# A change to a kernel

A Trainium2 kernel in raw Bass. Each change is traced through the code before it is run; then its result is given, and at the end why.

## The inputs

From the reference program:

~~~python
D_MODEL = 1024
BATCH = 1
SEQ = 1024
DEPTH = 1
GLA_HEADS = 4
GLA_DK = D_MODEL // 16
GLA_DV = D_MODEL // 8
GLA_RANK = 16
GLA_GATE_NORM = 16.0
ML_HEADS = 4
ML_DK = D_MODEL // 16
ML_DV = D_MODEL // 8
ML_CONV = 4
S5_GROUP = 16
S5_WIDTH = D_MODEL // 2
S5_GROUPS = S5_WIDTH // S5_GROUP
S5_STATE = 64
S5_DT_MIN = 0.001
S5_DT_MAX = 0.1
CHUNK = 64
FFN_HIDDEN = ((8 * D_MODEL + 767) // 768) * 256
N_BRANCH = 3
RMS_EPS = 1e-6
IN_SIZES = (
    GLA_HEADS * GLA_DK,
    GLA_HEADS * GLA_DK,
    GLA_HEADS * GLA_DV,
    GLA_RANK,
    GLA_HEADS * GLA_DV,
    ML_HEADS * ML_DK,
    ML_HEADS * ML_DK,
    ML_HEADS * ML_DV,
    ML_HEADS,
    ML_HEADS,
    ML_HEADS * ML_DV,
    S5_WIDTH,
    N_BRANCH * D_MODEL,
)
IN_DIM = sum(IN_SIZES)
DEPTH_2 = 2
MEM_LEN = 256
HEAD_DIM = 64
N_MIX_HEADS = D_MODEL // HEAD_DIM
N_MEM_HEADS = 4
N_TOK_HEADS = N_MIX_HEADS - N_MEM_HEADS
TOK_WIDTH = N_TOK_HEADS * HEAD_DIM
MEM_WIDTH = N_MEM_HEADS * HEAD_DIM
Q_LORA = 384
def setup_inputs(seed=0):
    out = dict(first_inputs(seed))
    for name, value in second_inputs(seed + 1).items():
        if name != "x":
            out[name + "_2"] = value
    return out
def setup_inputs(seed=0):
    import zlib
    import numpy as np
    out = dict(_drawn_inputs(seed))
    spreads = {}
    factors = {'ml_conv_b': 6.677,
     'ml_i_b': 7.322,
     's5_lam_re': 200.0,
     's5_glu_b': 8.0,
     'branch_gate_b': 8.0,
     'mla_q_norm_2': 8.0,
     'mla_kv_norm_2': 8.0,
     'lru_conv_b_2': 20.096,
     'lru_b_rgate_2': 64.0,
     'lru_b_igate_2': 56.961,
     'ln_g_2': 40.268,
     'ln_b_2': 21.52}
    for name, (base, spread) in spreads.items():
        noise = np.random.default_rng([zlib.crc32(name.encode()), seed]).standard_normal(out[name].shape)
        drawn = base * np.exp(spread * noise) if base else spread * noise
        out[name] = jnp.asarray(drawn.astype(out[name].dtype))
    for name, factor in factors.items():
        out[name] = (out[name] * factor).astype(out[name].dtype)
    return out
~~~

## The kernel

This version passes the check below. Parts that the changes do not touch are left out, as marked.

~~~python
import math
from contextlib import ExitStack
import numpy as np
import concourse.bass as bass
from concourse import mybir
F32 = mybir.dt.float32
F32R = mybir.dt.float32r
I32 = mybir.dt.int32
ACT = mybir.ActivationFunctionType
ALU = mybir.AluOpType
AX = mybir.AxisListType
P = 128
D = 1024
T = 1024
DT = D // P
HALF = 512
CH = T // P
# ... lines 18 to 23 left out
HEADS = 4
DK = 64
# ... lines 26 to 36 left out
VEC = {}
def _columns():
    at = 0
# ... lines 40 to 49 left out
CONST = {}
def _constants():
    at = 0
# ... lines 53 to 60 left out
        self.sem, self.n = sem, 0
class Link:
    def __init__(self, eng, count):
        self.eng, self.count, self.k, self.i, self.per = eng, count, 0, None, 0
    def loop(self, i, per):
        self.i, self.per, self.k = i, per, 0
# ... lines 67 to 73 left out
    def close(self, iters=1):
        if self.i is not None:
            assert self.k == self.per, (self.k, self.per)
        self.count.n += self.k * iters
def build(nc, a):
    ctx = ExitStack()
    with ctx:
        names = {}
        spans = []
        def sb_in(scope, name, shape, dt=F32, high=False):
# ... lines 84 to 97 left out
        def split_in(scope, name, n, cols=T, high=False):
            return tuple(sb_in(scope, f"{name}_{part}", [P, n, cols], F32R, high) for part in ("hi", "lo"))
        def sem(name):
            return Count(ctx.enter_context(nc.semaphore(name)))
        ps = ctx.enter_context(nc.psum_tensor("ps", [P, 8, HALF], F32))
        pair = [ps[:, 2 * p:2 * p + 2, :].rearrange("p a n -> p (a n)") for p in range(4)]
# ... lines 104 to 111 left out
        def V(name, j=0, n=1):
            at = VEC[name][0]
            return vec[:, at + j:at + j + n]
        def C(name, lo=0, hi=None):
            at, n = CONST[name]
            return cst[:, at + lo:at + (n if hi is None else hi)]
        ident, ones = C("ident"), C("ones")
# ... lines 119 to 121 left out
        pe_done = sem("pe_done")
        act_free = sem("act_free")
        dve_free = sem("dve_free")
        ada_full = [sem(f"ada_full{s}") for s in range(ADA_RING)]
        act_own = sem("act_own")
        dve_own = sem("dve_own")
# ... lines 128 to 130 left out
        act_out = sem("act_out")
        dve_out = sem("dve_out")
        pool_out = sem("pool_out")
        pe_s, pe_o, act_p, dve_o = sem("pe_s"), sem("pe_o"), sem("act_p"), sem("dve_o")
# ... lines 135 to 160 left out
        def three(w, x, out, start, stop, cols=None):
# ... lines 162 to 167 left out
        def linear(nm, kt, rhs, plan, emit, own=None, ntok=T, split_to=None, aside=None,
                   aside_act=None):
            ktp = kt
            U = len(plan)
# ... lines 172 to 199 left out
                def _(sp):
                    if iters == 1:
                        feed_raw(sp, None, s0, slots)
                    else:
                        with sp.Fori(0, iters, 1) as i:
                            feed_raw(sp, i, s0, slots)
# ... lines 206 to 270 left out
                def _(act):
                    if aside_act is not None:
                        aside_act(act)
                    evacuate("act", act)
                @block.vector
                def _(dve):
                    if aside is not None:
                        aside(dve)
                    evacuate("dve", dve)
# ... lines 280 to 304 left out
        def token_major(chunks, cols, kt, lhs, dest, aside=None, aside_act=None):
# ... lines 306 to 311 left out
                def _(sp):
                    feed_raw(sp, None, s0, slots)
# ... lines 314 to 340 left out
                def _(dve):
                    if aside is not None:
                        aside(dve)
                    for c in range(1, chunks, 2):
                        dve.wait_ge(pe_done.sem, base + slots - 1 + c + 1)
                        dest(c, nc.vector.tensor_copy, ps[:, c, 0:cols])
                @block.gpsimd
                def _(pool):
                    for sl in range(slots):
                        rest_of_slot(pool, None, s0 + sl + RING, slots)
# ... lines 351 to 355 left out
        def norm(src, n, groups, width, scale, out=None, bias=None, residual=None, gate=None, center=False,
                 split=None, kept=0):
# ... lines 358 to 377 left out
                def spread(g, p):
                    flat = dg[:, g].rearrange("p c j -> p (c j)")
                    for h in range(2):
                        mm = nc.tensor.matmul(pair[p][:, h * HALF:(h + 1) * HALF], ones,
                                              flat[:, h * HALF:(h + 1) * HALF], start=True, stop=True)
                    mm.then_inc(pe_done.sem, 1)
# ... lines 384 to 517 left out
        def split_block(n, src, parts, mul=None, func=None):
# ... lines 519 to 533 left out
                def _(dve):
                    for t in range(n + 2):
                        if t < n and mul is not None:
                            nc.vector.tensor_tensor(src(t), src(t), mul(t), ALU.mult).then_inc(dve_out.sem, 1)
                        if t >= 2 and t % 2 == 0:
                            rest(dve, nc.vector, t - 2)
                @block.gpsimd
                def _(pool):
                    for t in range(1, n, 2):
                        rest(pool, nc.gpsimd, t)
# ... lines 544 to 551 left out
                def _(sp):
                    sp.dma_start(dst, src).then_inc(loaded.sem, 16)
                    loaded.n += 16
                    sp.wait_ge(loaded.sem, loaded.n)
# ... lines 556 to 558 left out
                def _(sp):
                    for count, dst, src in transfers:
                        sp.dma_start(dst, src).then_inc(count.sem, 16)
                        count.n += 16
# ... lines 563 to 565 left out
                def _(sp):
                    sp.wait_ge(count.sem, count.n)
# ... lines 568 to 572 left out
        pick = sb_in(ada_scope, "ada_pick", [P, 4, P])
        act0_wide = sb_in(ada_scope, "ada_silu", [P, DT, P])
        picked = sem("ada_picked")
        base = pe_done.n
# ... lines 577 to 608 left out
            def _(pool):
                for n in range(RING):
                    rest_of_slot(pool, None, n, 0)
# ... lines 612 to 647 left out
        H = split_in(h_scope, "h", DT)
# ... lines 649 to 653 left out
        def by_chunk(parts):
            return lambda k, c: tuple(x[:, k, c * P:(c + 1) * P] for x in parts)
# ... lines 656 to 662 left out
        def act_to(dest, func, bias=None, scale=1.0):
# ... lines 664 to 667 left out
        small = sb_in(small_scope, "small", [68, T], high=True)
        y_scope = ctx.enter_context(ExitStack())
        with ExitStack() as scope:
# ... lines 671 to 729 left out
            with ExitStack() as s2:
# ... lines 731 to 739 left out
                with nc.Block() as block:
# ... lines 741 to 780 left out
                    def _(dve):
                        link = Link(dve, dve_own)
                        for lev in range(7):
# ... lines 784 to 791 left out
                            for c in range(CH):
# ... lines 793 to 805 left out
                                if c % 2:
                                    if c == 1:
                                        dve.wait_ge(act_out.sem, b_act + lev + 1)
                                    cols = slice((c - 1) * P, (c + 1) * P)
# ... lines 810 to 823 left out
            with ExitStack() as s2:
# ... lines 825 to 832 left out
                base, b_act, b_dve = pe_done.n, act_out.n, dve_out.n
                with nc.Block() as block:
                    @block.scalar
                    def _(act):
# ... lines 837 to 839 left out
                        nc.scalar.activation(e2[:], e2[:], ACT.Exp).then_inc(act_out.sem, 1)
                        for c in range(CH // 2):
                            act.wait_ge(pe_done.sem, base + c + 1)
                            nc.scalar.activation(keys[:, 2 * c:2 * c + 2].rearrange("p c a d -> p (c a d)"),
                                                 ps[:, c], ACT.Copy).then_inc(act_out.sem, 1)
                    @block.vector
                    def _(dve):
                        link = Link(dve, dve_own)
                        nc.vector.tensor_tensor(chunked(e2[:]),
                                                chunked(flat_cum)[:, :, P - 1:P].broadcast_to([P, 2 * CH, P]),
                                                chunked(flat_cum), ALU.subtract).then_inc(dve_out.sem, 1)
                        dve.wait_ge(act_out.sem, b_act + 1)
                        nc.vector.tensor_tensor(e1[:], e1[:], flat_q, ALU.mult).then_inc(dve_out.sem, 1)
                        dve.wait_ge(act_out.sem, b_act + 3)
# ... lines 854 to 857 left out
                        for c in range(2, CH):
                            for a_ in range(2):
                                at = (c - 1) * 2 + a_
                                ins = nc.vector.scalar_tensor_tensor(
# ... lines 862 to 867 left out
                    def _(pe):
                        pe.wait_ge(dve_out.sem, b_dve + 3)
                        for c in range(CH):
                            for a_ in range(2):
                                at = c * 2 + a_
# ... lines 873 to 876 left out
                        pe.wait_ge(act_out.sem, b_act + 3 + CH // 2)
                        for c in range(CH):
                            for h in range(HEADS):
                                at = c * 2 + h // 2
# ... lines 881 to 889 left out
                Y = sb_in(y_scope, "y", [P, 4, T], high=True)
# ... lines 891 to 908 left out
                    def _(act):
                        for h in range(HEADS):
                            act.wait_ge(pe_done.sem, base + h + 1)
                            nc.scalar.activation(Y[:, h], pair[h], ACT.Copy)
# ... lines 913 to 920 left out
        def gates(b, g, aside=None, aside_act=None):
            def sig(e, link, m, u, src, i):
                return nc.scalar.activation(g[:, m], src, ACT.Sigmoid,
                                            bias=V("gate_b", 0, 24)[:, bass.ds(m + 8 * b, 1)])
# ... lines 925 to 941 left out
        def conv(raw, n, w, b, out):
            def on_vector(dve):
                link = Link(dve, dve_own)
                for t in range(n):
                    link(nc.vector.tensor_scalar(out[:, t], raw[:, t, 3:3 + T], w(3, t), b(t), ALU.mult, ALU.add))
                    for tap in range(3):
                        ins = nc.vector.scalar_tensor_tensor(out[:, t], raw[:, t, tap:tap + T], w(tap, t),
                                                             out[:, t], ALU.mult, ALU.add)
                        if tap < 2:
                            link(ins)
                        else:
                            ins.then_inc(conv_ready.sem, 1)
                conv_ready.n += n
                link.close()
            return on_vector
        def zero_front(raw, n):
            with nc.Block() as block:
                @block.vector
                def _(dve):
# ... lines 961 to 1167 stand in the diff
            og = sb_in(scope, "ml_gate", [P, 4, T])
            def emit(e, link, m, u, src, i):
                link(nc.scalar.activation(og[:, m], src, ACT.Sigmoid))
                return nc.scalar.activation(og[:, m], og[:, m], ACT.Copy)
            linear(4, 8, from_h, ["act"] * 4, emit)
            split_block(4, lambda t: Y[:, t], YP, mul=lambda t: og[:, t])
        y_scope.close()
        m_scope = ctx.enter_context(ExitStack())
        merged = sb_in(m_scope, "merged", [P, DT, T], high=True)
        begin([(loaded, merged[:], spilled)])
        with ExitStack() as scope:
            g = sb_in(scope, "gates", [P, DT, T])
            gates(1, g)
            finish(loaded)
# ... lines 1182 to 1185 left out
        with ExitStack() as scope:
            b_scope = scope.enter_context(ExitStack())
            g = sb_in(g_scope, "gates", [P, DT, T], high=True)
            y_scope = ctx.enter_context(ExitStack())
            Y = sb_in(y_scope, "y", [P, 4, T], high=True)
# ... lines 1191 to 1205 left out
            b_act, b_dve = act_out.n, dve_out.n
            def discretise_act(act):
                nc.scalar.activation(W(0), V("log_step", 0, 16), ACT.Exp).then_inc(act_out.sem, 1)
                act.wait_ge(dve_out.sem, b_dve + 1)
                nc.scalar.activation(mag[:], W(2), ACT.Exp).then_inc(act_out.sem, 1)
                act.wait_ge(dve_out.sem, b_dve + 2)
                nc.scalar.activation(W(6), W(5), ACT.Sin, scale=6.283185)
                nc.scalar.activation(W(7), W(5), ACT.Sin, scale=3.1415925).then_inc(act_out.sem, 1)
            def discretise(dve):
# ... lines 1215 to 1219 left out
                dve.wait_ge(act_out.sem, b_act + 1)
# ... lines 1221 to 1224 left out
                tt(W(5), W(3), W(4), ALU.subtract).then_inc(dve_out.sem, 1)
                dve.wait_ge(act_out.sem, b_act + 3)
# ... lines 1227 to 1271 left out
                def _(pe):
                    for r in range(2):
                        for q_ in range(4):
                            mm = nc.tensor.transpose(pair[0][:, (r * 4 + q_) * P:(r * 4 + q_ + 1) * P],
                                                     bb[:, r, 4 * q_:4 * q_ + 4].rearrange("p t c -> p (t c)"), ident)
                    mm.then_inc(pe_done.sem, 1)
                @block.vector
                def _(dve):
                    dve.wait_ge(pe_done.sem, base + 1)
                    nc.vector.tensor_copy(bT[:].rearrange("p r q m -> p (r q m)"), pair[0])
            pe_done.n += 1
            with ExitStack() as s2:
# ... lines 1284 to 1296 left out
                b_pe, b_free, b_o, b_do = pe_done.n, dve_free.n, pe_o.n, dve_o.n
# ... lines 1298 to 1447 left out
        H = split_in(h_scope, "h", DT, high=True)
# ... lines 1449 to 1474 left out
                def _(sp):
                    feed_raw(sp, None, s0, 2 * FT)
# ... lines 1477 to 1495 left out
                def _(act):
                    for j in range(2 * FT):
                        act.wait_ge(pe_done.sem, base + j + 1)
                        if j % FT == FT - 1:
                            take(act, "act", lambda o, x: nc.scalar.activation(o, x, ACT.Copy), j // FT)
                        round_slot(act, None, s0 + j + RING, 0)
                @block.gpsimd
                def _(pool):
                    for j in range(2 * FT):
                        rest_of_slot(pool, None, s0 + j + RING, 0)
# ... lines 1506 to 1539 left out
        def attention(iters, U, dq, keys_n, scale, q_of, k_of, v_of, out_of, sfx, rounded, project=None):
# ... lines 1541 to 1604 left out
                        def _(sp):
                            looped(sp, lambda i: feed_raw(sp, i, s0, U))
                        @block.gpsimd
                        def _(pool):
                            looped(pool, lambda i: [rest_of_slot(pool, i, s0 + u + RING, U) for u in range(U)])
# ... lines 1610 to 1691 left out
                                            mm = nc.tensor.matmul(ps[:, 4 + n % 2, 0:P], ident, C("mask_kq"),
                                                                  start=False, stop=True)
# ... lines 1694 to 1812 left out
                    def _(dve):
                        nc.vector.memset(km[64:65], 1.0)
                        nc.vector.memset(vm[:], 1.0)
# ... lines 1816 to 1827 left out
                    def _(act):
                        nc.scalar.activation(kr[:], km[0:64], ACT.Copy)
                        for u in (0, 2):
                            nc.scalar.activation(qr[:, u], qm[0:64, u], ACT.Copy)
                    @block.vector
                    def _(dve):
                        for u in (1, 3):
                            nc.vector.tensor_copy(qr[:, u], qm[0:64, u])
# ... lines 1836 to 1853 left out
        H = split_in(h_scope, "h", DT)
# ... lines 1855 to 1932 left out
                def _(dve):
                    nc.vector.memset(vh[:], 1.0)
                    nc.vector.tensor_copy(kr[64:96], kh[64:96, 0])
# ... lines 1936 to 1973 left out
        H = split_in(h_scope, "h", DT, high=True)
# ... lines 1975 to 1980 left out
        with ExitStack() as scope:
# ... lines 1982 to 2018 left out
                def _(act):
                    for u in range(12):
                        act.wait_ge(pe_done.sem, base + u + 1)
                        nc.scalar.activation((r if u < 6 else ig)[:, u % 6], pair[u % 4], ACT.Sigmoid,
                                             bias=V("b_r" if u < 6 else "b_i", u % 6)).then_inc(act_free.sem, 1)
# ... lines 2024 to 2027 left out
            b_act, b_dve, b_own = act_out.n, dve_out.n, act_own.n
            with nc.Block() as block:
# ... lines 2030 to 2053 left out
                def _(act):
# ... lines 2055 to 2058 left out
                    for t in range(6):
                        act.wait_ge(dve_out.sem, b_dve + 2 + t)
                        nc.scalar.activation(th[:, t], r[:, t], ACT.Tanh)
                        nc.scalar.activation(r[:, t], r[:, t], ACT.Exp).then_inc(act_out.sem, 1)
                    for t in range(6):
                        act.wait_ge(dve_out.sem, b_dve + 8 + t)
                        nc.scalar.activation(th[:, t], th[:, t], ACT.Sqrt, scale=-1.0).then_inc(act_out.sem, 1)
# ... lines 2066 to 2074 left out
            def _(sp):
                sp.dma_start(a["out"], X3[:]).then_inc(stored.sem, 16)
                stored.n += 16
                sp.wait_ge(stored.sem, stored.n)
def _tiles(w, ktp=None, at=0):
    k, m = w.shape
    kt = k // P
# ... lines 2082 to 2098 left out
def _stream(i):
# ... lines 2100 to 2104 left out
    at, parts = 0, []
# ... lines 2106 to 2149 left out
def _vectors(i):
    out = np.zeros((P, NVEC), np.float32)
    def put(name, v):
        at, n = VEC[name]
        out[:, at:at + n] = _feature(v)
# ... lines 2155 to 2164 left out
    out[32:32 + HEADS, VEC["i_b"][0]] = i["ml_i_b"][0]
    out[64:64 + HEADS, VEC["f_b"][0]] = i["ml_f_b"][0]
    half = np.float32(10000.0) ** (-np.arange(16, dtype=np.float32) / np.float32(16))
    out[64:128, VEC["inv_freq"][0]] = np.tile(half, 4)
    out[96:128, VEC["rope_sign"][0]] = np.repeat(np.float32([-1, 1]), 16)
    return out
def _constant_array():
    out = np.zeros((P, NCONST), np.float32)
    j, i = np.arange(P)[:, None], np.arange(P)[None]
    def put(name, v):
        at, n = CONST[name]
        out[:, at:at + n] = v
    put("ident", j == i)
    put("diag", j == i)
# ... lines 2179 to 2185 stand in the diff
    j, i = np.arange(P)[:, None, None], np.arange(P)[None, None]
    half = (1 << np.arange(7))[None, :, None]
    same = j // (2 * half) == i // (2 * half)
    return (same & (j % (2 * half) < half) & (i % (2 * half) >= half)).astype(np.int32)
def _s5_blocks(re, im):
    out = np.zeros((2, 64, 2, 16, 2, 16), np.float32)
    for r, m in enumerate((re, im)):
        m = m.reshape(16, 2, 64, 16)
        for g in range(2):
            out[g, :, r, :, g] = m[:, g].transpose(1, 0, 2)
    return out.reshape(P, 2, 16, 32)
def _layout(i):
    i = {k: np.asarray(v) for k, v in i.items()}
    def slots(tiles):
        tiles = np.stack(tiles).reshape(-1, SLOT, P, P)
# ... lines 2201 to 2228 left out
~~~

## The check

Each version is built for the chip and then run in the instruction-level simulator with its race detector on. The run must end, and the outputs must be finite and agree with the reference within bounds. A version can fail by a data race, a semaphore race, a deadlock, NaN or inf, wrong values, a read of memory that it has not written, or a refusal by the build. The simulator fills memory that was never written with NaN and refuses most reads of bytes that still belong to an earlier tile.

## Change 1, to the kernel above

~~~diff
--- before.py
+++ after.py
@@ -961,207 +961,250 @@
                     nc.vector.memset(raw[:, :, 0:3], 0.0)
         with ExitStack() as scope:
             qk = sb_in(scope, "ml_qk", [P, 4, T])
-            v = sb_in(scope, "ml_v", [P, CH, 4 * P])
+            v = sb_in(scope, "ml_v", [P, CH, HEADS, P + HEADS])
             with ExitStack() as s2:
                 raw = sb_in(s2, "ml_raw", [P, 4, 3 + T])
                 zero_front(raw, 4)
+                with nc.Block() as block:
+                    @block.gpsimd
+                    def _(pool):
+                        nc.gpsimd.memset(v[:, :, :, P:P + HEADS], 0.0).then_inc(pool_out.sem, 1)
+                        pool_out.n += 1
+                        pool.wait_ge(pool_out.sem, pool_out.n)
+                        for h in range(HEADS):
+                            nc.gpsimd.memset(v[:, :, h, P + h:P + h + 1], 1.0)
                 linear(4, 8, from_h, ["act", "dve", "act", "dve"], copy_to(lambda m: raw[:, m, 3:3 + T]))
                 b_conv = conv_ready.n
                 def silu(act, sl):
                     for t in {0: (0, 1), 1: (2, 3)}.get(sl, ()):
                         act.wait_ge(conv_ready.sem, b_conv + t + 1)
                         nc.scalar.activation(qk[:, t], qk[:, t], ACT.Silu)
-                token_major(CH, 4 * P, DT, by_chunk(H), lambda c, op, src: op(v[:, c], src),
+                token_major(CH, 4 * P, DT, by_chunk(H), lambda c, op, src: op(v[:, c, :, 0:P], src.rearrange("p (h d) -> p h d", d=P)),
                             aside=conv(raw, 4, lambda tap, t: V("conv_w", 4 * tap + t), lambda t: V("conv_b", t), qk),
                             aside_act=silu)
             finish(stored)
             m_scope.close()
-            Mb = sb_in(scope, "ml_max", [P, HEADS, T])
-            eb = sb_in(scope, "ml_floor", [P, HEADS, T])
-            Gc = sb_in(scope, "ml_gain", [P, CH, HEADS])
+            y_scope = ctx.enter_context(ExitStack())
+            Y = sb_in(y_scope, "y", [P, 4, T], high=True)
             with ExitStack() as s2:
                 t0 = sb_in(s2, "ml_t0", [HEADS, T])
-                t1 = sb_in(s2, "ml_t1", [HEADS, T])
-                li = sb_in(s2, "ml_i", [HEADS, T])
+                G = sb_in(s2, "ml_G", [HEADS, T])
                 lf = sb_in(s2, "ml_f", [HEADS, T])
-                G = sb_in(s2, "ml_G", [HEADS, T])
-                M = sb_in(s2, "ml_M", [HEADS, T])
-                m_ = sb_in(s2, "ml_m", [HEADS, T])
-                base, b_act, b_dve, b_own = pe_done.n, act_out.n, dve_out.n, act_own.n
+                M = small[0:HEADS]
+                edge = sb_in(s2, "ml_edge", [HEADS, CH + 1])
+                fall = sb_in(s2, "ml_fall", [HEADS, CH])
+                rx = sb_in(s2, "ml_rows", [36, T], F32R)
+                selx = sb_in(s2, "ml_selx", [36, HEADS * P], F32R)
+                Gc = sb_in(s2, "ml_gain", [P, CH, HEADS])
+                kg = sb_in(s2, "ml_key_gain", [P, CH, HEADS])
+                fade = sb_in(s2, "ml_fade", [P, 2, CH])
+                qa = sb_in(s2, "ml_qa", [P, 2, T])
+                st = sb_in(s2, "ml_state", [P, CH - 1, 2, P + HEADS])
+                pr = sb_in(s2, "ml_pr", [P, 2, T])
+                kt = pr[:].rearrange("p a (c d) -> p (a c) d", d=HEADS * DK).rearrange("p c (h d) -> p c h d", d=DK)
+                rows_l, rows_s, rows_e = sem("ml_rows_log"), sem("ml_rows_soft"), sem("ml_rows_edge")
+                rows_m, rows_a, floor_s = sem("ml_rows_max"), sem("ml_rows_alpha"), sem("ml_floor")
+                keys_t, cols_t, alpha_t = sem("ml_keys_turned"), sem("ml_cols_turned"), sem("ml_alpha_spread")
+                cols_s, alpha_s, qa_s, kt_s = sem("ml_cols"), sem("ml_alpha"), sem("ml_qa"), sem("ml_kt")
+                added, states = sem("ml_added"), sem("ml_states")
+                max_t, score_t, arg_s, wt_s, pr_s = (sem("ml_max_spread"), sem("ml_scores"), sem("ml_arg"),
+                                                     sem("ml_weights"), sem("ml_products"))
+                num_t, num_s, den_t = sem("ml_num"), sem("ml_num_taken"), sem("ml_den")
+                inv_s, inv_t, y_s = sem("ml_inverse"), sem("ml_inverse_spread"), sem("ml_y")
+                act_link = sem("ml_act_own")
+                strip = lambda h: slice(64 * (h % 2), 64 * (h % 2) + 64)
+                chunk = lambda c: slice(c * P, (c + 1) * P)
+                by_chunk_ = lambda ap: ap.rearrange("p (c j) -> p c j", j=P)
+                heads = range(HEADS)
+                den = ps[0:HEADS, 6:8].rearrange("p a n -> p (a n)")
                 with nc.Block() as block:
                     @block.vector
                     def _(dve):
                         link = Link(dve, dve_own)
-                        link(nc.vector.tensor_scalar(li[:], small[32:36], V("i_b")[32:36], None, ALU.add))
+                        tt = nc.vector.tensor_tensor
+                        nc.vector.memset(rx[:].bitcast(F32), 0.0)
+                        nc.vector.tensor_copy(selx[:], C("sel")[0:36])
+                        link(nc.vector.tensor_scalar(G[:], small[32:36], V("i_b")[32:36], None, ALU.add))
                         link(nc.vector.tensor_scalar(lf[:], small[64:68], V("f_b")[64:68], None, ALU.add))
-                        nc.vector.scalar_tensor_tensor(t0[:], lf[:], -1.0, lf[:], ALU.mult, ALU.max).then_inc(dve_out.sem, 1)
-                        dve.wait_ge(act_out.sem, b_act + 1)
-                        link(nc.vector.scalar_tensor_tensor(lf[:], lf[:], 0.0, t1[:], ALU.min, ALU.subtract))
+                        nc.vector.scalar_tensor_tensor(t0[:], lf[:], -1.0, lf[:], ALU.mult, ALU.max).then_inc(rows_l.sem, 1)
+                        dve.wait_ge(rows_s.sem, 1)
+                        link(nc.vector.scalar_tensor_tensor(lf[:], lf[:], 0.0, M, ALU.min, ALU.subtract))
                         one = ones[0:HEADS, 0:1].broadcast_to([HEADS, T])
                         link(nc.vector.tensor_tensor_scan(t0[:], one, lf[:], 0.0, ALU.mult, ALU.add))
-                        link(nc.vector.tensor_tensor(G[:], li[:], t0[:], ALU.subtract))
-                        link(nc.vector.tensor_tensor_scan(M[:], G[:], G[:], 0.0, ALU.max, ALU.max))
-                        nc.vector.tensor_tensor(m_[:], t0[:], M[:], ALU.add).then_inc(dve_out.sem, 1)
-                        dve.wait_ge(pe_done.sem, base + 1)
-                        nc.vector.tensor_copy(Gc[:].rearrange("p c h -> p (c h)"), ps[:, 0, 0:CH * HEADS]
-                                              ).then_inc(dve_free.sem, 1)
-                        for h in range(HEADS):
-                            dve.wait_ge(pe_done.sem, base + 2 + 2 * h)
-                            nc.vector.tensor_copy(Mb[:, h], pair[(2 * h + 1) % 4]).then_inc(dve_free.sem, 1)
+                        link(tt(G[:], G[:], t0[:], ALU.subtract))
+                        link(nc.vector.tensor_tensor_scan(M, G[:], G[:], 0.0, ALU.max, ALU.max))
+                        nc.vector.memset(edge[:, 0:1], 0.0)
+                        link(nc.vector.tensor_copy(edge[:, 1:CH + 1], by_chunk_(M)[:, :, P - 1]))
+                        tt(fall[:], edge[:, 0:CH], edge[:, 1:CH + 1], ALU.subtract)
+                        tt(by_chunk_(lf[:]), by_chunk_(G[:]), edge[:, 1:CH + 1].unsqueeze(2).broadcast_to([HEADS, CH, P]),
+                           ALU.subtract).then_inc(rows_e.sem, 1)
+                        tt(t0[:], t0[:], M, ALU.add).then_inc(rows_l.sem, 1)
+                        dve.wait_ge(cols_t.sem, 1)
+                        link(tt(by_chunk_(lf[:]), edge[:, 0:CH].unsqueeze(2).broadcast_to([HEADS, CH, P]),
+                                by_chunk_(M), ALU.subtract))
+                        link(nc.vector.tensor_copy(rx[0:HEADS], lf[:]))
+                        tt(rx[32:36], lf[:], rx[0:HEADS].bitcast(F32), ALU.subtract).then_inc(rows_a.sem, 1)
+                        dve.wait_ge(cols_s.sem, 1)
+                        for a_ in range(2):
+                            dve.wait_ge(keys_t.sem, a_ + 1)
+                            tt(kt[:, :, 2 * a_:2 * a_ + 2], pair[a_].rearrange("p (c h d) -> p c h d", h=2, d=DK),
+                               kg[:, :, 2 * a_:2 * a_ + 2].unsqueeze(3).broadcast_to([P, CH, 2, DK]), ALU.mult
+                               ).then_inc(kt_s.sem, 1)
+                        dve.wait_ge(alpha_t.sem, 2)
+                        link(nc.vector.tensor_copy(rx[0:HEADS], M))
+                        tt(rx[32:36], M, rx[0:HEADS].bitcast(F32), ALU.subtract).then_inc(rows_m.sem, 1)
+                        for a_ in range(2):
+                            dve.wait_ge(alpha_s.sem, a_ + 1)
+                            tt(qa[:, a_], qk[:, a_], qa[:, a_], ALU.mult).then_inc(qa_s.sem, 1)
+                        def argument(h):
+                            dve.wait_ge(max_t.sem, h + 1)
+                            if h >= 2:
+                                dve.wait_ge(num_t.sem, h - 1)
+                                dve.wait_ge(den_t.sem, h - 1)
+                            tt(by_chunk_(pr[:, h % 2]), by_chunk_(pair[0]), C("mask_kq").unsqueeze(1).broadcast_to([P, CH, P]),
+                               ALU.subtract).then_inc(arg_s.sem, 1)
+                        for a_ in range(2):
+                            dve.wait_ge(added.sem, a_ + 1)
+                            for c in range(1, CH):
+                                at = ps[:, 3 * a_ + (c - 1) // 3, (c - 1) % 3 * 132:(c - 1) % 3 * 132 + 132]
+                                if c == 1:
+                                    ins = nc.vector.tensor_copy(st[:, 0, a_], at)
+                                else:
+                                    ins = nc.vector.scalar_tensor_tensor(st[:, c - 1, a_], st[:, c - 2, a_],
+                                                                         fade[:, a_, c - 1:c], at, ALU.mult, ALU.add)
+                                if c < CH - 1:
+                                    link(ins)
+                            ins.then_inc(states.sem, 1)
+                        argument(0)
+                        for h in heads:
+                            dve.wait_ge(score_t.sem, h + 1)
+                            dve.wait_ge(wt_s.sem, h + 1)
+                            nc.vector.scalar_tensor_tensor(pr[:, h % 2], pair[1], DK ** -0.5, pr[:, h % 2], ALU.mult,
+                                                           ALU.mult).then_inc(pr_s.sem, 1)
+                            if h < 3:
+                                argument(h + 1)
+                        dve.wait_ge(den_t.sem, HEADS)
+                        dve.wait_ge(floor_s.sem, 1)
+                        link(nc.vector.scalar_tensor_tensor(t0[:], den, -1.0, t0[:], ALU.mult, ALU.max))
+                        link(tt(t0[:], den, t0[:], ALU.max))
+                        link(nc.vector.reciprocal(t0[:], t0[:]))
+                        link(nc.vector.tensor_copy(rx[0:HEADS], t0[:]))
+                        tt(rx[32:36], t0[:], rx[0:HEADS].bitcast(F32), ALU.subtract).then_inc(inv_s.sem, 1)
+                        for h in heads:
+                            dve.wait_ge(inv_t.sem, h + 1)
+                            dve.wait_ge(num_s.sem, h + 1)
+                            tt(Y[:, h], Y[:, h], pair[h % 2], ALU.mult).then_inc(y_s.sem, 1)
                         link.close()
                     @block.scalar
                     def _(act):
-                        act.wait_ge(dve_out.sem, b_dve + 1)
-                        nc.scalar.activation(t1[:], t0[:], ACT.Exp, scale=-1.0).then_inc(act_own.sem, 1)
-                        act.wait_ge(act_own.sem, b_own + 1)
-                        nc.scalar.activation(t1[:], t1[:], ACT.Ln, bias=1.0).then_inc(act_out.sem, 1)
-                        for h in range(HEADS):
-                            act.wait_ge(pe_done.sem, base + 3 + 2 * h)
-                            nc.scalar.activation(eb[:, h], pair[(2 * h + 2) % 4], ACT.Exp, scale=-1.0
-                                                 ).then_inc(act_free.sem, 1)
+                        act.wait_ge(rows_l.sem, 1)
+                        nc.scalar.activation(M, t0[:], ACT.Exp, scale=-1.0).then_inc(act_link.sem, 1)
+                        act.wait_ge(act_link.sem, 1)
+                        nc.scalar.activation(M, M, ACT.Ln, bias=1.0).then_inc(rows_s.sem, 1)
+                        act.wait_ge(cols_t.sem, 1)
+                        nc.scalar.activation(Gc[:].rearrange("p c h -> p (c h)"), ps[:, 4, 0:32], ACT.Copy)
+                        nc.scalar.activation(fade[:].rearrange("p a c -> p (a c)"), ps[:, 4, 64:80], ACT.Exp)
+                        nc.scalar.activation(kg[:].rearrange("p c h -> p (c h)"), ps[:, 4, 32:64], ACT.Exp
+                                             ).then_inc(act_link.sem, 1)
+                        act.wait_ge(act_link.sem, 2)
+                        nc.scalar.activation(kg[:], kg[:], ACT.Copy, scale=DK ** -0.5).then_inc(cols_s.sem, 1)
+                        for a_ in range(2):
+                            act.wait_ge(alpha_t.sem, a_ + 1)
+                            nc.scalar.activation(qa[:, a_], pair[3], ACT.Exp).then_inc(alpha_s.sem, 1)
+                        act.wait_ge(rows_l.sem, 2)
+                        nc.scalar.activation(t0[:], t0[:], ACT.Exp, scale=-1.0).then_inc(floor_s.sem, 1)
+                        for h in heads:
+                            act.wait_ge(arg_s.sem, h + 1)
+                            for c in range(CH):
+                                ins = nc.scalar.activation(pr[:, h % 2, chunk(c)], pr[:, h % 2, chunk(c)], ACT.Exp,
+                                                           bias=Gc[:, c, h:h + 1], scale=-1.0)
+                            ins.then_inc(wt_s.sem, 1)
+                            act.wait_ge(num_t.sem, h + 1)
+                            nc.scalar.activation(Y[:, h], pair[2], ACT.Copy).then_inc(num_s.sem, 1)
                     @block.tensor
                     def _(pe):
-                        pe.wait_ge(dve_out.sem, b_dve + 2)
-                        for c in range(CH):
-                            mm = nc.tensor.transpose(ps[:, 0, c * HEADS:(c + 1) * HEADS], G[:, c * P:(c + 1) * P],
-                                                     ident[0:HEADS, 0:HEADS])
-                        mm.then_inc(pe_done.sem, 1)
-                        for h in range(HEADS):
-                            pick = C("sel", h * P, (h + 1) * P)[0:HEADS]
-                            for j, src in enumerate((M, m_)):
-                                job = 2 * h + 1 + j
-                                if job >= 4:
-                                    if job == 4:
-                                        pe.wait_ge(dve_free.sem, dve_free.n + 1)
-                                    elif (job - 4) % 2:
-                                        pe.wait_ge(dve_free.sem, dve_free.n + 1 + (job - 4 + 1) // 2)
-                                    else:
-                                        pe.wait_ge(act_free.sem, act_free.n + (job - 4) // 2)
-                                for half in range(2):
-                                    cols = slice(half * HALF, (half + 1) * HALF)
-                                    mm = nc.tensor.matmul(pair[job % 4][:, cols], pick, src[:, cols], start=True,
-                                                          stop=True)
-                                mm.then_inc(pe_done.sem, 1)
-                pe_done.n += 1 + 2 * HEADS
-                act_own.n += 1
-                act_out.n += 1
-                dve_out.n += 2
-                dve_free.n += 1 + HEADS
-                act_free.n += HEADS
+                        for a_ in range(2):
+                            for c in range(CH):
+                                mm = nc.tensor.transpose(pair[a_][:, chunk(c)], qk[:, 2 + a_, chunk(c)], ident)
+                            mm.then_inc(keys_t.sem, 1)
+                        pe.wait_ge(rows_e.sem, 1)
+                        for j, src in enumerate((G, lf)):
+                            for c in range(CH):
+                                nc.tensor.transpose(ps[:, 4, 32 * j + c * HEADS:32 * j + (c + 1) * HEADS],
+                                                    src[:, chunk(c)], ident[0:HEADS, 0:HEADS])
+                        for a_ in range(2):
+                            mm = nc.tensor.matmul(ps[:, 4, 64 + CH * a_:64 + CH * a_ + CH],
+                                                  C("sel", 2 * a_ * P + 64, 2 * a_ * P + 192)[0:HEADS], fall[:],
+                                                  start=True, stop=True)
+                        mm.then_inc(cols_t.sem, 1)
+                        pe.wait_ge(rows_a.sem, 1)
+                        for a_ in range(2):
+                            if a_:
+                                pe.wait_ge(alpha_s.sem, 1)
+                            for half in range(2):
+                                cols = slice(half * HALF, (half + 1) * HALF)
+                                mm = nc.tensor.matmul(pair[3][:, cols], selx[:, 2 * a_ * P + 64:2 * a_ * P + 192],
+                                                      rx[:, cols], start=True, stop=True)
+                            mm.then_inc(alpha_t.sem, 1)
+                        pe.wait_ge(kt_s.sem, 2)
+                        for a_ in range(2):
+                            for c in range(CH - 1):
+                                for h in (2 * a_, 2 * a_ + 1):
+                                    mm = nc.tensor.matmul(ps[strip(h), 3 * a_ + c // 3, c % 3 * 132:c % 3 * 132 + 132],
+                                                          kt[:, c, h], v[:, c, h], start=True, stop=True)
+                            mm.then_inc(added.sem, 1)
+                        def spread(out, src, h, done):
+                            for half in range(2):
+                                cols = slice(half * HALF, (half + 1) * HALF)
+                                mm = nc.tensor.matmul(out[:, cols], selx[:, h * P:(h + 1) * P], src[:, cols],
+                                                      start=True, stop=True)
+                            mm.then_inc(done.sem, 1)
+                        def scores(h):
+                            if h:
+                                pe.wait_ge(pr_s.sem, h)
+                            for c in range(CH):
+                                mm = nc.tensor.matmul(pair[1][:, chunk(c)], qk[strip(h), 2 + h // 2, chunk(c)],
+                                                      qk[strip(h), h // 2, chunk(c)], start=True, stop=True)
+                            mm.then_inc(score_t.sem, 1)
+                        pe.wait_ge(states.sem, 2)
+                        pe.wait_ge(rows_m.sem, 1)
+                        pe.wait_ge(qa_s.sem, 2)
+                        spread(pair[0], rx, 0, max_t)
+                        scores(0)
+                        for h in heads:
+                            a_ = h // 2
+                            if h < 3:
+                                pe.wait_ge(arg_s.sem, h + 1)
+                                spread(pair[0], rx, h + 1, max_t)
+                            pe.wait_ge(pr_s.sem, h + 1)
+                            if h:
+                                pe.wait_ge(num_s.sem, h)
+                            for c in range(CH):
+                                mm = nc.tensor.matmul(pair[2][:, chunk(c)], v[:, c, h, 0:P], pr[:, h % 2, chunk(c)],
+                                                      start=True, stop=(c == 0))
+                                if c:
+                                    mm = nc.tensor.matmul(pair[2][:, chunk(c)], st[strip(h), c - 1, a_, 0:P],
+                                                          qa[strip(h), a_, chunk(c)], start=False, stop=True)
+                            mm.then_inc(num_t.sem, 1)
+                            if h < 3:
+                                scores(h + 1)
+                            for half in range(2):
+                                cols = slice(half * HALF, (half + 1) * HALF)
+                                mm = nc.tensor.matmul(den[:, cols], v[:, 0, h, P:P + HEADS], pr[:, h % 2, cols],
+                                                      start=(h == 0), stop=False, skip_group_check=True)
+                            if h:
+                                pe.wait_ge(den_t.sem, h)
+                            for c in range(1, CH):
+                                mm = nc.tensor.matmul(den[:, chunk(c)], st[strip(h), c - 1, a_, P:P + HEADS],
+                                                      qa[strip(h), a_, chunk(c)], start=False,
+                                                      stop=(h == HEADS - 1), skip_group_check=True)
+                            mm.then_inc(den_t.sem, 1)
+                        pe.wait_ge(inv_s.sem, 1)
+                        for h in heads:
+                            if h >= 2:
+                                pe.wait_ge(y_s.sem, h - 1)
+                            spread(pair[h % 2], rx, h, inv_t)
             small_scope.close()
-            y_scope = ctx.enter_context(ExitStack())
-            Y = sb_in(y_scope, "y", [P, 4, T], high=True)
-            with ExitStack() as s2:
-                arg = sb_in(s2, "ml_arg", [P, 2, P])
-                wt = sb_in(s2, "ml_wt", [P, 3, HALF])
-                pr = sb_in(s2, "ml_pr", [P, 4, HALF])
-                den = sb_in(s2, "ml_den", [P, HALF])
-                steps = [(h, t, s) for h in range(HEADS) for t in range(2) for s in range(4 * t + 4)]
-                groups = [(h, t) for h in range(HEADS) for t in range(2)]
-                ends = [n for n, (h, t, s) in enumerate(steps) if s == 4 * t + 3]
-                b_s, b_o, b_p, b_do, b_act, b_out = pe_s.n, pe_o.n, act_p.n, dve_o.n, act_out.n, dve_out.n
-                diag_steps = [n for n, (h, t, s) in enumerate(steps) if s >= 4 * t]
-                span = lambda t, s: (max(HALF * t, P * s), HALF * (t + 1))
-                arg_ready = sem("ml_arg_ready")
-                def scaled_keys(h, s):
-                    return qk[64 * (h % 2):64 * (h % 2) + 64, 2 + h // 2, s * P:(s + 1) * P]
-                with nc.Block() as block:
-                    @block.tensor
-                    def _(pe):
-                        def weigh(n):
-                            h, t, s = steps[n]
-                            lo, hi = span(t, s)
-                            g = groups.index((h, t))
-                            pe.wait_ge(dve_out.sem, b_out + n + 1)
-                            if s == 0 and g >= 2:
-                                pe.wait_ge(dve_o.sem, b_do + g - 1)
-                            o = slice(lo - HALF * t, HALF)
-                            nc.tensor.matmul(ps[:, 4 + 2 * (g % 2), o], v[:, s, h * P:(h + 1) * P],
-                                             pr[:, n % 4, 0:hi - lo], start=(s == 0), stop=(s == 4 * t + 3))
-                            nc.tensor.matmul(ps[:, 5 + 2 * (g % 2), o], ones, pr[:, n % 4, 0:hi - lo],
-                                             start=(s == 0), stop=(s == 4 * t + 3)).then_inc(pe_o.sem, 1)
-                        for n, (h, t, s) in enumerate(steps):
-                            lo, hi = span(t, s)
-                            if n >= 4:
-                                pe.wait_ge(dve_out.sem, b_out + n - 3)
-                            nc.tensor.matmul(ps[:, n % 4, 0:hi - lo], scaled_keys(h, s),
-                                             qk[64 * (h % 2):64 * (h % 2) + 64, h // 2, lo:hi],
-                                             start=True, stop=True).then_inc(pe_s.sem, 1)
-                            if n >= 3:
-                                weigh(n - 3)
-                        weigh(len(steps) - 3)
-                        weigh(len(steps) - 2)
-                        weigh(len(steps) - 1)
-                    @block.scalar
-                    def _(act):
-                        for n, (h, t, s) in enumerate(steps):
-                            lo, hi = span(t, s)
-                            if n >= 3:
-                                act.wait_ge(dve_out.sem, b_out + n - 2)
-                            if s >= 4 * t:
-                                d = diag_steps.index(n)
-                                act.wait_ge(arg_ready.sem, d + 1)
-                                ins = nc.scalar.activation(wt[:, n % 3, 0:P], arg[:, d % 2], ACT.Exp,
-                                                           bias=Gc[:, s, h:h + 1], scale=-1.0)
-                                if hi - lo > P:
-                                    ins = nc.scalar.activation(wt[:, n % 3, P:hi - lo], Mb[:, h, lo + P:hi], ACT.Exp,
-                                                               bias=Gc[:, s, h:h + 1], scale=-1.0)
-                            else:
-                                ins = nc.scalar.activation(wt[:, n % 3, 0:hi - lo], Mb[:, h, lo:hi], ACT.Exp,
-                                                           bias=Gc[:, s, h:h + 1], scale=-1.0)
-                            ins.then_inc(act_p.sem, 1)
-                    @block.vector
-                    def _(dve):
-                        link = Link(dve, dve_own)
-                        def exponent(d):
-                            if d >= len(diag_steps):
-                                return
-                            h, t, s = steps[diag_steps[d]]
-                            if d >= 2:
-                                dve.wait_ge(act_p.sem, b_p + diag_steps[d - 2] + 1)
-                            nc.vector.tensor_tensor(arg[:, d % 2], Mb[:, h, s * P:(s + 1) * P], C("mask_kq"),
-                                                    ALU.subtract).then_inc(arg_ready.sem, 1)
-                        exponent(0)
-                        exponent(1)
-                        d = 2
-                        def normalise(g, part):
-                            h, t = groups[g]
-                            sums = ps[:, 5 + 2 * (g % 2)]
-                            if part == 0:
-                                dve.wait_ge(pe_o.sem, b_o + ends[g] + 1)
-                                link(nc.vector.scalar_tensor_tensor(den[:], sums, -1.0,
-                                                                    eb[:, h, HALF * t:HALF * (t + 1)], ALU.mult,
-                                                                    ALU.max))
-                                link(nc.vector.tensor_tensor(den[:], sums, den[:], ALU.max))
-                            if part == 1:
-                                link(nc.vector.reciprocal(den[:], den[:]))
-                            if part == 2:
-                                nc.vector.tensor_tensor(Y[:, h, HALF * t:HALF * (t + 1)], ps[:, 4 + 2 * (g % 2)],
-                                                        den[:], ALU.mult).then_inc(dve_o.sem, 1)
-                                dve.wait_ge(dve_o.sem, b_do + g + 1)
-                        for n in range(len(steps) + 5):
-                            if n < len(steps):
-                                h, t, s = steps[n]
-                                lo, hi = span(t, s)
-                                dve.wait_ge(pe_s.sem, b_s + n + 1)
-                                dve.wait_ge(act_p.sem, b_p + n + 1)
-                                if n >= 4:
-                                    dve.wait_ge(pe_o.sem, b_o + n - 3)
-                                nc.vector.scalar_tensor_tensor(pr[:, n % 4, 0:hi - lo], ps[:, n % 4, 0:hi - lo],
-                                                               DK ** -0.5, wt[:, n % 3, 0:hi - lo], ALU.mult,
-                                                               ALU.mult).then_inc(dve_out.sem, 1)
-                                if n in diag_steps:
-                                    exponent(d)
-                                    d += 1
-                            for g, end in enumerate(ends):
-                                if 2 <= n - end <= 4:
-                                    normalise(g, n - end - 2)
-                        link.close()
-                pe_s.n += len(steps)
-                pe_o.n += len(steps)
-                act_p.n += len(steps)
-                dve_out.n += len(steps)
-                dve_o.n += len(groups)
         yp_scope = ctx.enter_context(ExitStack())
         YP = split_in(yp_scope, "y_parts", 4)
         with ExitStack() as scope:
@@ -2179,7 +2222,7 @@
     put("ones", 1.0)
     put("mask_qk", np.where(i <= j, 0.0, -BIG))
     put("mask_kq", np.where(j <= i, 0.0, -BIG))
-    put("sel", np.arange(P)[:, None] == np.arange(HEADS * P)[None] // P)
+    put("sel", (j % 32 == np.arange(HEADS * P)[None] // P) & (j < 36))
     put("ramp", np.arange(32)[None])
     return out
 def _gla_masks():
~~~

### Trace

1. Hunks in order.
- `v` becomes `[P, CH, HEADS, P + HEADS]`; a gpsimd block memsets its four extra columns, using `pool_out`; the `token_major` destination becomes `v[:, c, :, 0:P]`.
- `Mb`, `eb` and the two old blocks go, with their `pe_done`, `act_out`, `dve_out`, `pe_s`, `pe_o`, `act_p` and `dve_o` counts. `Y` is allocated earlier, while `small` lives.
- One new chunked block has about 27 fresh semaphores, `M = small[0:HEADS]`, `rx`/`selx` in F32R, `kt` aliasing `pr`, and PSUM banks 0-7.
- `sel` also gets ones in rows 32-35.

2. `v` columns. The pool zeroes columns 128-131, waits on `pool_out`, then writes 1.0 at column `P + h` of head h. The block ends before `token_major`, which writes only 0:128. The source `[P, 512]` viewed `(h d)` is `[P, 4, 128]`, matching the destination. All 132 columns are written before PE reads `v[:, c, h]`. The memset touches SBUF only, as GpSimd must.

3. Gate rows. `M` is rows 0-3 of `small`; the gates are at 32-35 and 64-67. ACT writes `M` after `rows_l` 1, orders Exp before Ln by `act_link` 1, and raises `rows_s`. DVE waits `rows_s` before overwriting `t0` and reading `M`. Every dependent DVE step is linked: `lf`, scan, `G`, `M`, `edge`. `memset(edge[:, 0:1])` precedes the linked copy on the same engine, so it is done too. `rows_e` follows `fall` and `lf`. `t0` becomes `t0 + M`, `rows_l` 2, and ACT waits 2 before the floor Exp.

4. Columns and keys. PE turns the keys into banks 0-1 and 2-3 (`keys_t` 1, 2), then writes bank 4: columns 0-31 from `G`, 32-63 from `lf`, 64-79 from `fall`. `cols_t` comes from the last matmul; the Trainium skill's TensorE page states that MATMULs complete in program order. May DVE overwrite `lf` then? It waits `cols_t` 1, so yes. ACT reads bank 4 three times; `kg` is scaled in place after `act_link` 2, then `cols_s`. DVE does not read bank 4 meanwhile.

5. Spreads. `rx` is zeroed through `bitcast(F32)` over 36 rows, then rows 0-3 get the rounded part and 32-35 the remainder. `selx` columns 64:192 give head 0 for 64 columns and head 1 for 64; for `a_` = 1, 320:448 give heads 2 and 3. Rows 4-31 of `selx` are zero because `j % 32` is 4 to 31 against heads 0-3. Rows 0-3 of `sel` are unchanged, so a `[0:HEADS]` reader sees the same. Both inputs of the remainder start at partition 0, so no quadrant mismatch arises. The rewriting of `rx` with `M` waits `alpha_t` 2; with the inverse it follows `argument(3)`, which waited `max_t` 4. PE has finished reading each time. Alpha uses banks 6-7, and the second spread waits `alpha_s` 1.

6. States. `kt[:, c, h]` is `[128, 64]`, at offset `c * 256 + h * 64` in `pr`. The output for c = 0, 3, 6 with `a_` = 0 is banks 0, 1, 2; for `a_` = 1 banks 3, 4, 5. Three times 132 is 396 columns, below 512. Banks 0-3 held turned keys: `kt_s` 2 closes those reads. Bank 4 was read by ACT before `cols_s`, which DVE waited before `kt_s`, so that is closed too. DVE reads banks 0-2 after `added` 1 while PE may write 3-5: different banks. Index check at c = 7: DVE reads slot 6, bank `3a + 2`, column 0, which PE wrote as c = 6. `fade[:, a_, c - 1]` is the Exp of `edge[c-1] - edge[c]`, the fade from state c-2 to c-1. Linked until the last. `kg` carries `DK ** -0.5`, so the query side needs no second scale.

7. Head loop, h = 0. PE waits `states` 2, `rows_m`, `qa_s` 2, then spreads `M` into banks 0-1 and scores into 2-3. `argument(0)` overwrites `pr` slot 0 after `added` 2, so `kt` has been consumed; slot 1 likewise. ACT applies Exp per chunk with `Gc`, giving exp(G - M + mask). DVE multiplies by the score after `score_t` 1 and `wt_s` 1. PE spreads head 1 after `arg_s` 1, waits `pr_s` 1, and writes the numerator in banks 4-5, whose state reads ended at `states` 2.

8. Middle and last trip. At h = 2, `argument(2)` waits `num_t` 1 and `den_t` 1: both readers of slot 0 from head 0. PE's numerator waits `num_s` 2, and scores(3) follows `pr_s` 3, so bank pair 1 has been read. At h = 3 there is no further spread, and `argument(3)` waits 2 and 2. Is there a cycle? PE needs `pr_s` 4, which needs `wt_s` 4; ACT needs `num_t` 3, already issued by PE, and `arg_s` 4, which needs `max_t` 4 and the counts above. All come from earlier PE instructions. No cycle.

9. Accumulation bits. In the numerator each chunk opens with `start=True` and, for every chunk but 0, adds one state product before the next chunk opens; clearing the bank's bits leaves finished data, as the Trainium skill's PSUM page says. The denominator starts each of banks 6 and 7 once, at h = 0, and adds afterwards. Row h receives the ones column `P + h`; the other rows receive zero. Chunk 0 has no `stop=True`: the same page says `last_mm` has no observable effect, and `skip_group_check=True` is on these calls. How far the builder's flag reaches is not printed. Could row tiles collide in one bank? Strips 0-63 and 64-127 of different heads are separated by `den_t` and `num_s` waits; a 128-row matmul shares rows with either strip, and MATMULs run in order.

10. Tail. DVE waits `den_t` 4 and `floor_s` 1, computes max(-den, floor), max with den and the reciprocal, all linked, then raises `inv_s`. PE spreads into pairs 0 and 1, last read before `inv_s`; h = 2, 3 wait `y_s` 1, 2. DVE waits `num_s` before reading `Y`. `kg`, `fade` and alpha exponents are at most 0, so nothing overflows there; masked entries go to exp(-BIG).

11. Space. New live data is about 58 KiB with `Y`, plus 4 KiB for `small`; the old second block held about 65 KiB and the first about 60 with `small`. Growth is absent. Whether `small` freed under `Y` suits the allocator rests on omitted lines 84-97; `spans` is there, and its behaviour is not printed. The removed counts leave with their increments, so later bases agree.

12. Weighing. No ordering gap, no missing write and no index fault was found. The riskiest access is `argument(h)` reusing a `pr` slot and the `kt` bytes under it, closed by `added` 2, `num_t` and `den_t`. Remaining doubt is in builder acceptance: the F32 memset under an F32R operand, and the broadcast views with three free dims. The forecast is a pass.

Verdict before the run: it passes the check (chance of passing: 77 in 100).

### Result

The version passed the check. It also gave the right result on a Trainium2 chip.

## Why change 1 passed

A near version failed with a data race:

~~~text
PsumBankConflict: PSUM bank conflict (core 0): PE WRITE(ps) and the earlier PE WRITE(ps) both use PSUM bank 6, partitions 0-31, and nothing orders them: the earlier instruction is PE instruction #2204 and engine PE is only synchronized with PE instructions through #2199. PSUM collision: two Tensor Engine matmuls from different row tiles (stationary operands at SBUF partitions 0 and 64, tiling mode 64x32) write the same PSUM bank quadrant (partitions 0-3 and 0-3) without ordering. The PE array runs different row tiles of one tiling mode concurrently; on trn2 this is NRT error 1004 (PSUM_COLLISION) at 4 or more fp32 columns per matmul and silently wrong sums at 1-2 columns.
[cut]
~~~

From that version to this one:

~~~diff
--- before.py
+++ after.py
@@ -1193,4 +1193,6 @@
                                 mm = nc.tensor.matmul(den[:, cols], v[:, 0, h, P:P + HEADS], pr[:, h % 2, cols],
                                                       start=(h == 0), stop=False, skip_group_check=True)
+                            if h:
+                                pe.wait_ge(den_t.sem, h)
                             for c in range(1, CH):
                                 mm = nc.tensor.matmul(den[:, chunk(c)], st[strip(h), c - 1, a_, P:P + HEADS],
~~~

The easiest place to break is the shared denominator. All four heads add into `den`, banks 6 and 7, partitions 0-3. The state matmuls take `st[strip(h), c - 1, a_, P:P + HEADS]`, so their stationary operand starts at partition 0 for even heads and 64 for odd ones: different row tiles writing one bank quadrant.

The PSUM page and the message both state the deciding rule: different row tiles of one tiling mode must not write one bank quadrant at once, and software must order them. Queue order does not.

`pe.wait_ge(den_t.sem, h)` does this. `den_t` rises on the last state matmul of each head, so head h's state matmuls start after head h-1's have completed. The near version lacks exactly that wait. Its other waits do not cover the gap: `num_s` follows the numerator, issued before the previous head's denominator, and `argument(h)` waits only `den_t` h-1, which is head h-2. The message names bank 6, partitions 0-3, mode 64x32; likely an even head's state matmuls against the next odd head's. The 128-row matmuls between them did not count as ordering.

The other split-row writers are ordered too: scores by `pe.wait_ge(pr_s.sem, h)`, numerators by `pe.wait_ge(num_s.sem, h)`.

The trace in hindsight. The forecast was right. Step 9 decided it, asking whether row tiles collide and naming `den_t` and `num_s`; step 8 gave `pr_s` for the scores. Step 9's added "MATMULs run in order" would not protect two row tiles: the near version kept program order, with 128-row matmuls between, and failed with a data race.

Step 11 is false in "the first about 60 with `small`": `Mb` and `eb` 32 KiB plus seven rows 28 KiB make 60, and `small` makes 64. "Growth is absent" overlooks `v`, 512 bytes larger per partition, though the peak still falls. Step 12 ranks `argument(h)` riskiest; the near run points at `den`.

Step 11 on the allocator and step 9 on the group flag rested on unprinted lines. The pass settles both, with the bitcast memset and broadcast views.

To carry over. When matmuls of one tiling mode whose stationary operands start at different partitions accumulate into one PSUM bank quadrant, look for a semaphore wait on the earlier row tile's completion, or an explicit drain, between them; program order on the tensor queue, or a full-height matmul between, did not satisfy the checker here.
